# A change to a kernel

A Trainium2 kernel in raw Bass. Each change is traced through the code before it is run; then its result is given, and at the end why.

## The inputs

From the reference program:

~~~python
D_MODEL = 1024
BATCH = 1
SEQ = 512
DEPTH = 2
CHUNK = 64
N_MIXERS = 4
RMS_EPS = 1e-6
A_HEADS = 16
A_HEAD_DIM = D_MODEL // A_HEADS
A_WIDTH = A_HEADS * A_HEAD_DIM
A_LEFT_CHUNKS = 8
A_BAND = (A_LEFT_CHUNKS + 1) * CHUNK
A_MAX_REL = 256
A_REL_SIZE = (CHUNK - 1) + A_MAX_REL + 1
SG_FF = 6 * D_MODEL
SG_HALF = SG_FF // 2
SG_GROUPS = 8
SG_WINDOW = 128
GLA_HEADS = 4
GLA_KEY_WIDTH = D_MODEL // 2
GLA_VALUE_WIDTH = D_MODEL
GLA_DK = GLA_KEY_WIDTH // GLA_HEADS
GLA_DV = GLA_VALUE_WIDTH // GLA_HEADS
GLA_GATE_RANK = 16
GLA_TAU = 16.0
GLA_IN_WIDTH = 2 * GLA_KEY_WIDTH + 2 * GLA_VALUE_WIDTH + GLA_GATE_RANK
SB_HEADS = 16
SB_HEAD_DIM = D_MODEL // SB_HEADS
SB_WIDTH = SB_HEADS * SB_HEAD_DIM
SB_BLOCK = 128
FFN_HIDDEN = 4 * D_MODEL
DEPTH_2 = 1
ATTN_WIDTH = 512
N_HEADS = 8
HEAD_DIM = 64
N_KV_GROUPS = 2
HEADS_PER_GROUP = N_HEADS // N_KV_GROUPS
KV_WIDTH = N_KV_GROUPS * HEAD_DIM
CMP_LEN = 32
CMP_STRIDE = 16
CMP_HIDDEN = 256
SEL_BLOCK = 64
SEL_TOPN = 16
def setup_inputs(seed=0):
    out = dict(first_inputs(seed))
    for name, value in second_inputs(seed + 1).items():
        if name != "x":
            out[name + "_2"] = value
    return out
def setup_inputs(seed=0):
    import zlib
    import numpy as np
    out = dict(_drawn_inputs(seed))
    spreads = {}
    factors = {'norm_mix': 3.529,
     'a_q_gain': 8.0,
     'a_k_gain': 8.0,
     'a_rel_bias': 3.118,
     'b_v_gain': 6.637,
     'b_b_s': 5.618,
     'b_ada_2': 8.0,
     'norm_g_2': 8.0,
     'q_norm_g_2': 8.0,
     'k_cmp_norm_g_2': 21.679,
     'k_slc_norm_g_2': 8.0,
     'k_win_norm_g_2': 8.0,
     'cmp_pos_k_2': 8.0,
     'cmp_pos_v_2': 8.0,
     'cmp_w1_k_2': 6.278,
     'cmp_w2_k_2': 6.613,
     'ssm_a_re_2': 64.0,
     'ssm_a_im_2': 64.0,
     'ssm_log_dt_2': 64.0,
     'ssm_b_re_2': 64.0,
     'ssm_b_im_2': 64.0,
     'ssm_c_re_2': 64.0,
     'ssm_c_im_2': 64.0,
     'glu_w_2': 3.521,
     'glu_b_2': 200.0}
    for name, (base, spread) in spreads.items():
        noise = np.random.default_rng([zlib.crc32(name.encode()), seed]).standard_normal(out[name].shape)
        drawn = base * np.exp(spread * noise) if base else spread * noise
        out[name] = __import__('jax').numpy.asarray(drawn.astype(out[name].dtype))
    for name, factor in factors.items():
        out[name] = (out[name] * factor).astype(out[name].dtype)
    return out
~~~

## The kernel

This version passes the check below. Parts that the changes do not touch are left out, as marked.

~~~python
import concourse.bass as bass
from concourse import mybir
from concourse.alu_op_type import AluOpType as ALU
from contextlib import ExitStack
import math
F32 = mybir.dt.float32
F32R = mybir.dt.float32r
ACT = mybir.ActivationFunctionType
AX = mybir.AxisListType
P = 128
T = 512
D = 1024
KT = D // P
TT = T // P
HT = T // 2
# ... lines 16 to 30 left out
S_FFN1 = S_BUO + N_BUO
S_HQ = S_FFN1 + N_FFN
S_HKV = S_HQ + 2
# ... lines 34 to 41 stand in the diff
ADA2_TILES = 24
N_ADA = 2 * ADA_TILES + ADA2_TILES
ADA_FIRST = 12
# ... lines 45 to 47 left out
A_HEADS, HD = 16, 64
SG_HALF, SG_GROUPS = 3072, 8
H_HEADS, H_GROUPS, N_BR = 8, 2, 3
CMP_N, CMP_PAD = 31, 32
G_ALL, CH, ST, L = 32, 16, 64, 8
NCH = T // L
GB = 8
# ... lines 55 to 60 left out
def program(nc, I, out, tab_d, tz_d):
    ctx = ExitStack()
    with ctx:
        sems = {}
        def sem(name):
            if name not in sems:
                sems[name] = ctx.enter_context(nc.semaphore(name))
            return sems[name]
        def sb(name, shape, dt=F32):
            return ctx.enter_context(nc.sbuf_tensor(name, shape, dt))
        ARENA = nc.sbuf_base + 31 & ~31
        placed = [0]
        def at(name, offset, shape, dt=F32):
            size = 4 * math.prod(shape[1:])
            assert ARENA + offset + size <= nc.sbuf_usable_end, (name, offset, size)
            return nc.alloc_sbuf_tensor_at(name, shape, dt, offset=ARENA + offset)
        def seq(name, shape, dt=F32):
            o = placed[0]
            placed[0] += 4 * math.prod(shape[1:]) + 31 & ~31
            return at(name, o, shape, dt)
        K = 1024
        placed[0] = 109 * K
# ... lines 83 to 94 left out
        ident = seq("ident", [P, P])
# ... lines 96 to 101 left out
        neg_max = seq("neg_max", [P, 8])
        row_sum = seq("row_sum", [P, 8])
        row_inv = seq("row_inv", [P, 8])
# ... lines 105 to 134 left out
        za = at("za", 0, [P, 4, T])
        zs = at("zs", 8 * K, [P, 4, T])
        uT = at("uT", 16 * K, [P, 4, T])
        hq = at("hq", 24 * K, [P, 4, T])
# ... lines 139 to 147 stand in the diff
        h_qr = at("h_qr", 56 * K, [P, TT, 512])
        h_kn = at("h_kn", 64 * K, [P, TT, 256])
# ... lines 150 to 152 left out
        crT = at("crT", 72 * K, [P, 2, T])
        bl_hi = at("bl_hi", 76 * K, [P, 16, 2 * CMP_PAD], F32R)
# ... lines 155 to 167 stand in the diff
        kg_b = seq("kg_b", [P, 4, HD])
        wg = seq("wg", [P, KT, 24])
# ... lines 170 to 175 stand in the diff
        kcsq = seq("kcsq", [CMP_PAD, H_GROUPS, HD])
# ... lines 177 to 184 stand in the diff
        s5_tab = seq("s5_tab", [P, TAB_W])
        PAR = ["xr", "th", "kk", "r1", "sn", "cs", "h2", "nr", "d2", "fr", "fs", "t1", "t2", "t3", "er", "ei"]
        par = {x: seq("s5_" + x, [P, GB]) for x in PAR}
# ... lines 188 to 207 left out
        def tables(tile):
            cut = parts(tile, TAB)
            return {name: v if name == "r8" else v.rearrange("p (g n) -> p g n", g=GB) for name, v in cut.items()}
        s5_i = parts(s5_in, dict(ar=GB, ai=GB, dt=GB, Bo=GB * CH, Bx=GB * CH, Co=GB * CH, Cx=GB * CH, sgn=2))
        s5_i = {n: v.rearrange("p (g c) -> p g c", c=CH) if n[0] in "BC" else v for n, v in s5_i.items()}
# ... lines 213 to 219 stand in the diff
        v_b = at("v_b", 44 * K, [P, GB, NCH])
        v_c = at("v_c", 90 * K, [P, GB, NCH])
        wst = at("wst", 88 * K, [P, GB, NCH])
# ... lines 223 to 230 left out
        ps = [ctx.enter_context(nc.psum_tensor(f"ps{b}", [P, 512], F32)) for b in range(8)]
        block = ctx.enter_context(nc.Block())
        class Count:
# ... lines 234 to 238 left out
            def add(self, name, n=1):
                self.at[name] = self.at.get(name, 0) + n
                return self(name)
            def base(self, name):
# ... lines 243 to 252 left out
        def ps_of(c):
            return ps[c.base("bank") % 8]
        def wait(eng, name, value):
            if not isinstance(value, int) or value > 0:
# ... lines 257 to 263 stand in the diff
                self.starts, self.uses = starts, uses
            def use(self, s):
                return self.starts.index(s) if s in self.starts else None
            def copy(self, s):
# ... lines 268 to 276 stand in the diff
            for i in range(4):
                sp.dma_start(ada_first[:, q * i:q * (i + 1), :], I["ada"][q * i:q * (i + 1)].rearrange("k p d -> p k d"))\
# ... lines 279 to 294 left out
        def _(gp):
            for s in range(2):
                gp.dma_start(cond[:, s, :], I["c"][s:s + 1, :].to_broadcast([P, D])).then_inc(sem("c_in"), 16)
# ... lines 298 to 305 left out
            gp.wait_ge(sem("acc_free"), 4 + 4 * len(A_WALK))
# ... lines 307 to 313 left out
            def s5_tables(layer):
# ... lines 315 to 318 left out
                for b in range(2):
# ... lines 320 to 330 left out
                    gp.wait_ge(sem("tab_done"), blk + 1)
                    gp.dma_start(tab_d[blk], s5_tab[:]).then_inc(sem("s5_stored"), 16)
                    ada(k + per + middle + 2, k + 2 * per + (0 if b else 2))
            gp.wait_ge(sem("slab_used"), S_FFN0)
            s5_tables(0)
            gp.wait_ge(sem("slab_used"), S_BV)
            gp.wait_ge(sem("s5_stored"), 16 * (L + 1) * 2)
            gp.dma_start(b_ws[:], I["b_ws"]).then_inc(sem("bws_in"), 16)
            gp.dma_start(b_bs[:], I["b_bs"][0:1].to_broadcast([P, SG_GROUPS, P])).then_inc(sem("bws_in"), 16)
            ada(64, 2 * ADA_TILES)
            gp.wait_ge(sem("slab_used"), S_FFN1)
            s5_tables(1)
            gp.wait_ge(sem("ada_used"), N_ADA)
            gp.wait_ge(sem("s5_stored"), 16 * (L + 1) * NBLK)
            small = [("h_cmask", h_cmask), ("h_flag", h_flag), ("cos", cos), ("sin", sin), ("qg_b", qg_b), ("kg_b", kg_b),
                     ("wg", wg), ("posT", posT), ("w2c", w2c), ("kcg_b", kcg_b), ("h_mask", h_mask), ("glu_b", glu_b)]
            for name, tile in small:
# ... lines 348 to 356 stand in the diff
                gp.dma_start(Tz[b % 2][:], tz_d[b]).then_inc(sem(f"tab_in{b % 2}"), 16)
        @block.tensor
        def _(pe):
            c = Count()
            mm = nc.tensor.matmul
            def bank(full=False):
                wait(pe, "acc_free", c("bank", -7))
                b = ps_of(c)
                c.add("bank")
                return b
# ... lines 367 to 371 left out
            def slab_t(x, nk=KT, tiles=2, ready=None, first=True, final=True, after=None, banks=None, n=T):
                s = c.base("slab") % 2
                wait(pe, "lo_done", c("slab", 1))
                for m in range(tiles):
                    b = banks[m] if banks else bank()
                    for k in range(nk):
                        if ready and m == 0:
                            pe.wait_ge(sem(ready[0]), c(ready[1], k + 1))
                        cols = slice((k * tiles + m) * P, (k * tiles + m + 1) * P)
                        last = three(b[:, 0:n], (w_hi[s][:, cols], w_lo[s][:, cols]), (x[0](k), x[1](k)),
                                     first and k == 0, final and k == nk - 1)
                    last.then_inc(sem("slab_used" if m == tiles - 1 else "acc_full"), 1)
                    if after:
                        after(m)
                if ready:
                    c.add(ready[1], nk)
                c.add("slab")
            def tile_of(hi, lo):
                return (lambda k: hi[:, k, :]), (lambda k: lo[:, k, :])
            H = tile_of(h_hi, h_lo)
            def panel_natural():
                bs = [bank() for _ in range(TT)]
                for half in range(2):
                    s = c.base("slab") % 2
                    wait(pe, "lo_done", c("slab", 1))
                    for t in range(TT):
                        ts = slice(t * P, (t + 1) * P)
# ... lines 399 to 410 left out
            def sums(half):
# ... lines 412 to 415 left out
                for t in range(2):
                    ts = slice(HT * half + t * P, HT * half + (t + 1) * P)
# ... lines 418 to 420 left out
            def spread(half):
                n, _, b = norm_banks[half]
                pe.wait_ge(sem("acc_free"), n)
# ... lines 424 to 434 left out
            def half_tiles(x, half, ready, beside):
                for j in range(2):
                    s = (c.base("slab") + j) % 2
                    wait(pe, "lo_done", c("slab", 1 + j))
                    for m in range(2):
                        b = bank()
                        for k in range(KT):
                            ready(k)
                            cols, ts = slice((k * 2 + m) * P, (k * 2 + m + 1) * P), slice(HT * half, HT * half + HT)
# ... lines 444 to 497 left out
            def transposes(src, signal, parts=P):
                b, col = bank(), 0
                for a in src:
                    w = a.shape[0]
                    last = nc.tensor.transpose(b[0:a.shape[-1], col:col + w], a, ident[0:w, 0:w])
                    col += w
                last.then_inc(sem(signal), 1)
# ... lines 505 to 536 left out
            def side(plan, s, pair):
                u = plan.use(s)
                if u is None:
                    return
                sl = c.base("slab") % 2
                if plan.slab(s):
                    wait(pe, "lo_done", c("slab", 1))
                wait(pe, "side_free", base[0])
                base[0] += 1
                for k in range(KT):
                    o, w, x, move = pair(u, k, sl)
                    last = three(o, w, x, k == 0, k == KT - 1, weights_move=move)
                last.then_inc(sem("slab_used" if u % plan.uses == plan.uses - 1 else "acc_full"), 1)
                if u % plan.uses == plan.uses - 1:
                    c.add("slab")
# ... lines 552 to 602 left out
            pe.wait_ge(sem("acc_free"), c("bank"))
            def score_a(u):
                h, it = u
# ... lines 606 to 609 left out
                    pe.wait_ge(sem("side_free"), 2 * TT)
# ... lines 611 to 652 left out
            transposes([gT[:, t * P:(t + 1) * P] for t in range(TT)], "gates_turned")
            slab_t(H)
# ... lines 655 to 665 stand in the diff
                for half in range(2):
                    s = c.base("slab") % 2
                    wait(pe, "lo_done", c("slab", 1))
# ... lines 669 to 674 left out
                def turn(m, kind=kind):
                    if m == 0:
                        pe.wait_ge(sem("hT_copied"), kind + 1)
# ... lines 678 to 712 stand in the diff
                    src = [uT[:, b, :].rearrange("p (n j) -> p j n", j=L)[:, 4 * part + j, :] for j in range(4)]
                else:
                    src = [U[:, g, :] for g in range(8)]
                col = 0
                for a in src:
                    w = a.shape[0]
# ... lines 719 to 726 stand in the diff
            def states(blk):
                t = tables(s5_t[blk % 2])
# ... lines 729 to 759 left out
        def _(act):
            c = Count()
            A = nc.scalar.activation
            def split():
                n = c.base("split")
                if c.reg is None and n >= N_SLABS:
                    return
                s = n % 2
                act.wait_ge(sem(f"raw_in{s}"), (c("split", -s) if c.reg is None else c("split", -s)) * 8 + 16)
                wait(act, "slab_used", c("split", -1))
                A(w_hi[s][:], w_raw[:, s, :], ACT.Copy).then_inc(sem("hi_done"), 1)
                c.add("split")
            def full(m, tiles=2):
# ... lines 773 to 779 left out
            def skip_t(tiles=2):
                split()
                c.add("full", tiles - 1)
                c.add("bank", tiles)
                c.add("slab")
# ... lines 785 to 803 left out
            def square(o, half):
                act.wait_ge(sem("acc_free"), c("bank"))
                i = o if half is None else o + 3 * half
                ts = slice(0, T) if half is None else slice(HT * half, HT * half + HT)
# ... lines 808 to 845 left out
            SHIFT = 0, 24, 48, 72, 96
# ... lines 847 to 853 left out
                        act.wait_ge(sem("acc_free"), c("bank"))
# ... lines 855 to 861 left out
            def side(plan, s, place):
                if plan.slab(s):
                    split()
                u = plan.copy(s)
                if u is not None:
                    if u % plan.uses == plan.uses - 1:
                        c.add("slab")
                        act.wait_ge(sem("slab_used"), c("slab"))
                    else:
                        act.wait_ge(sem("acc_full"), c.add("full"))
                    o = place(u)
                    A(o, ps[7][:, 0:o.shape[-1]], ACT.Copy).then_inc(sem("side_free"), 1)
            def u_copy(b, part):
                act.wait_ge(sem("u_full"), 3 * b + part + 1)
                if part < 2:
                    o = U[:, :, 64 * part:64 * part + 64].rearrange("n g (j c) -> n j g c", c=CH)
                    A(o, ps[7][0:NCH, :].rearrange("n (j g c) -> n j g c", j=4, g=8), ACT.Copy).then_inc(sem("side_free"), 1)
                else:
                    A(UT[:, GB * b:GB * b + GB, :], ps[7][:].rearrange("p (g n) -> p g n", n=NCH), ACT.Copy).then_inc(sem("side_free"), 1)
# ... lines 881 to 966 left out
                act.wait_ge(sem("acc_free"), c("bank", -behind))
                A(hid_hi[:, g % 4, ts], relu2[:, g % 2, 0:HT], ACT.Copy).then_inc(sem("hid_hi_done"), 1)
            def high(g, behind):
                act.wait_ge(sem("acc_free"), c("bank", -behind))
# ... lines 971 to 992 left out
                        act.wait_ge(sem("acc_free"), c("bank"))
# ... lines 994 to 1023 left out
                        act.wait_ge(sem("acc_free"), c("bank"))
# ... lines 1025 to 1045 left out
            A(rstd[:, 0:16], stat[:, 0:16], ACT.Sqrt, bias=eps[:], scale=1.0 / HD).then_inc(sem("h_std"), 1)
# ... lines 1047 to 1051 left out
            A(h_gts[:], h_gts[:], ACT.Sigmoid).then_inc(sem("gts_done"), 1)
            c.add("bank", 10)
            for kind in range(2):
# ... lines 1055 to 1057 left out
                c.add("bank", 2)
                skip_t()
                act.wait_ge(sem("hdn_copied"), kind + 1)
# ... lines 1061 to 1077 stand in the diff
                    act.wait_ge(sem("y_mm"), 2 * blk + q + 1)
                    o = y_nat[blk // 2][:, blk % 2, :, 64 * q:64 * q + 64].rearrange("n i (g c) -> n g i c", c=CH)
                    A(o, ps_of(c)[0:NCH, :].rearrange("n (g i c) -> n g i c", g=4, i=L), ACT.Gelu_apprx_tanh).then_inc(sem("yn_gelu"), 1)
                    c.add("bank")
            for ct in range(4):
                act.wait_ge(sem("yt_done"), ct + 1)
                A(y_hi[:, ct, :], yT[:, ct, :], ACT.Copy).then_inc(sem("y_hi_done"), 1)
                c.add("bank")
            split()
            for m in range(4):
                b = full(m, 4)
                if m >= 2:
                    act.wait_ge(sem("acc_free"), c("bank", -2))
                A(sg_t[:, m % 2, :], b[:], ACT.Sigmoid, bias=glu_b[:, m:m + 1]).then_inc(sem("sg_done"), 1)
                act.wait_ge(sem("mx_done"), m + 1)
                A(h_hi[:, 4 + m, :], mx_t[:, m % 2, :], ACT.Copy).then_inc(sem("mix_hi"), 1)
# ... lines 1094 to 1097 left out
        def _(dve):
            c = Count()
            V = nc.vector
            tt, ts_, stt, cp = V.tensor_tensor, V.tensor_scalar, V.scalar_tensor_tensor, V.tensor_copy
            def step(ins, *more):
                for i in (ins, *more):
                    i.then_inc(sem("dve_step"), 1)
                    c.add("step")
                dve.wait_ge(sem("dve_step"), c("step"))
            def split():
                n = c.base("split")
                if c.reg is None and n >= N_SLABS:
                    return
                s = n % 2
                dve.wait_ge(sem("hi_done"), c("split", 1))
                tt(w_lo[s][:], w_raw[:, s, :], w_hi[s][:].bitcast(F32), ALU.subtract).then_inc(sem("lo_done"), 1)
                c.add("split")
            def full(m, tiles=2):
# ... lines 1116 to 1122 left out
            def free(ins, n=1):
                ins.then_inc(sem("acc_free"), n)
            def freed():
                dve.wait_ge(sem("acc_free"), c("bank"))
            def ada(n, which):
                for _ in range(n):
# ... lines 1129 to 1135 left out
                    V.tensor_tensor_reduce(out=w, in0=w, in1=cond[:, which, :], scale=1.0, scalar=0.0, op0=ALU.mult, op1=ALU.add,
                                           accum_out=mod_s[:, o:o + 1]).then_inc(sem("ada_used"), 1)
# ... lines 1138 to 1155 left out
            def add_square(o, half=None):
                n, i = c.base("tails") - 1, o + 3 * (half or 0)
                ts = slice(0, T) if half is None else slice(HT * half, HT * half + HT)
# ... lines 1159 to 1161 left out
            def residual_half(g, o, half):
                b = full(o % 2 if half else 0)
                ts = slice(HT * half, HT * half + HT)
# ... lines 1165 to 1192 left out
            SHIFT = 0, 24, 48, 72, 96
# ... lines 1194 to 1598 left out
            def half(tile, k, between=lambda: None):
                split()
                for m in range(2):
                    b = full(m)
                    free(cp(tile[:, 2 * k + m, :], b[:]))
                    if m == 0:
                        between()
                c.add("slab")
            def blocks(kind):
                ins = []
# ... lines 1609 to 1618 left out
            def split_blocks(kind):
                step(cp(bl_hi[:], bl[:]))
                tt(bl_lo[:], bl[:], bl_hi[:].bitcast(F32), ALU.subtract).then_inc(sem("bl_done"), 1)
                dve.wait_ge(sem("bl_done"), kind + 1)
            half(crT, 0)
            dve.wait_ge(sem("gates_turned"), 1)
            free(cp(h_gts[:], ps_of(c)[:, 0:TT * 24].rearrange("p (t n) -> p t n", n=24)))
# ... lines 1626 to 1642 stand in the diff
                c.add("slab")
                if kind == 0:
# ... lines 1645 to 1651 left out
                V.engine_nop().then_inc(sem("hT_copied"), 1)
                if kind == 0:
                    split_blocks(1)
                def turned():
                    dve.wait_ge(sem("hT_turned"), kind + 1)
                    free(cp(hdn[:, kind, :, :], ps_of(c)[:, 0:4 * CMP_PAD].rearrange("p (m n) -> p m n", m=2)))
# ... lines 1658 to 1705 stand in the diff
                    if i >= 2:
                        dve.wait_ge(sem("hx_done"), i - 1)
                    tt(h_gate[:, i % 2, :], ps_of(c)[:], za[:, i, :], ALU.mult).then_inc(sem("hxo_gated"), 1)
                    c.add("bank")
                if i:
                    dve.wait_ge(sem("hxo_hi"), i)
                    free(V.engine_nop())
                    tt(o_lo[:, i - 1, :], h_gate[:, (i - 1) % 2, :], o_hi[:, i - 1, :].bitcast(F32), ALU.subtract).then_inc(sem("hx_done"), 1)
# ... lines 1714 to 1719 left out
            for blk in range(NBLK):
# ... lines 1721 to 1738 left out
                tt(v_b[:, :, 1:], wst[:, :, 0:NCH - 1], t["Ei"][:, :, 0:NCH - 1], ALU.mult).then_inc(sem("st_done"), 1)
            y_free(NBLK - 1)
            for ct in range(4):
                dve.wait_ge(sem("yt_full"), ct + 1)
                cp(yT[:, ct, :].rearrange("p (n i) -> p i n", i=L), ps_of(c)[:].rearrange("p (i n) -> p i n", n=NCH)).then_inc(sem("yt_done"), 1)
                dve.wait_ge(sem("yt_done"), ct + 1)
                free(V.engine_nop())
                c.add("bank")
# ... lines 1747 to 1752 stand in the diff
                if m >= 2:
                    dve.wait_ge(sem("mix_lo"), m - 1)
                free(tt(mx_t[:, m % 2, :], sg_t[:, m % 2, :], yT[:, m, :], ALU.mult))
                freed()
                tt(mx_t[:, m % 2, :], mx_t[:, m % 2, :], zs[:, m, :], ALU.mult).then_inc(sem("mx_done"), 1)
                dve.wait_ge(sem("mix_hi"), m + 1)
                tt(h_lo[:, 4 + m, :], mx_t[:, m % 2, :], h_hi[:, 4 + m, :].bitcast(F32), ALU.subtract).then_inc(sem("mix_lo"), 1)
            c.add("slab")
            for s in range(4):
                split()
                for m in range(2):
                    o = 2 * s + m
                    b = full(m)
                    stt(xT[:, o, :], b[:], mod[:, 112 + o:113 + o], xT[:, o, :], ALU.mult, ALU.add).then_inc(sem("x_final"), 1)
# ... lines 1767 to 1769 left out
def kernel(**inputs):
# ... lines 1771 to 1776 left out
        K, N = w.shape
        return w.reshape(K // 512, 4, 128, N // 512, 512).transpose(3, 0, 2, 1, 4).reshape(-1, 128, SLAB)
    def transposed(w):
        K, N = w.shape
        return w.reshape(8, 128, N // 256, 256).transpose(2, 1, 0, 3).reshape(-1, 128, SLAB)
    def down(w, parts):
        return [transposed(x) for x in np.split(w, parts, axis=0)]
# ... lines 1784 to 1792 left out
    q, kcr, vcr, ksl, vsl, kwn, vwn, z_a, g_br, u, z_s = (w[:, cols[i]:cols[i + 1]] for i in range(11))
    heads = lambda m, n: m.reshape(m.shape[0], 8, n)[:, order].reshape(m.shape[0], 8 * n)
    w_out = a["w_out_2"][0]
# ... lines 1796 to 1807 stand in the diff
    A = {"slabs": slabs, "ada": np.concatenate([ada(a["ada_w"][0]), ada(a["ada_w"][1]), ada(a["w_ada_2"][0])]),
         "xT": a["x"][0].T.reshape(KT, 128, T).transpose(1, 0, 2), "ident": np.eye(128),
# ... lines 1810 to 1812 left out
         "aqk_g": np.stack([np.tile(a["a_q_gain"][0], 2), np.tile(a["a_k_gain"][0], 2)], 1),
         "bv_g": col(a["b_v_gain"][0]), "c": np.concatenate([a["c"], a["c_2"]])}
    p, y = np.arange(128)[:, None], np.arange(T)[None, :]
    bias = a["a_rel_bias"][0][:, np.clip(p - y + 384, -63, 256) + 63]
# ... lines 1817 to 1822 left out
    A["h_cmask"] = tiles(np.where(np.arange(CMP_PAD)[None, :] * 16 + 31 <= t[:, None], 0.0, -BIG))
    A["h_cmask"][:, :, CMP_N] = -BIG
    A["h_flag"] = tiles((t >= 31)[:, None])[:, :, 0]
# ... lines 1826 to 1838 left out
    half = np.repeat([-1.0, 1.0], 64)
# ... lines 1840 to 1851 left out
    arrays, I = {}, {}
# ... lines 1853 to 1855 left out
        I[name] = nc.dram_tensor(f"in_{name}", v.shape, F32, kind="ExternalInput").ap()
# ... lines 1857 to 1863 left out
~~~

## The check

Each version is built for the chip and then run in the instruction-level simulator with its race detector on. The run must end, and the outputs must be finite and agree with the reference within bounds. A version can fail by a data race, a semaphore race, a deadlock, NaN or inf, wrong values, a read of memory that it has not written, or a refusal by the build. The simulator fills memory that was never written with NaN and refuses most reads of bytes that still belong to an earlier tile.

## Change 1, to the kernel above

~~~diff
--- before.py
+++ after.py
@@ -34,8 +34,8 @@
 S_HCR = S_HKV + 2
 S_HCK = S_HCR + 2
 S_HCV = S_HCK + 3
-S_HU = S_HCV + 4
-S_HGLU = S_HU + 2
+S_HZ = S_HCV + 3
+S_HGLU = S_HZ + 3
 S_HOUT = S_HGLU + 1
 N_SLABS = S_HOUT + 4
 ADA_TILES = 48
@@ -139,9 +139,8 @@
         hqr = at("hqr", 32 * K, [P, 4, T])
         hk = at("hk", 40 * K, [P, 2, T])
         hv = at("hv", 44 * K, [P, TT, 256])
-        h_p = at("h_p", 48 * K, [P, 4, T])
-        h_pt = at("h_pt", 56 * K, [P, 3, T])
-        h_s = at("h_s", 62 * K, [P, 3, T])
+        h_p = at("h_p", 48 * K, [P, 5, T])
+        h_pt = at("h_pt", 58 * K, [P, 3, T])
         h_o = at("h_o", 72 * K, [P, TT, 512])
         h_qn = at("h_qn", 48 * K, [P, TT, 512])
         h_sq = at("h_sq", 56 * K, [P, TT, 512])
@@ -155,13 +154,17 @@
         bl_lo = at("bl_lo", 80 * K, [P, 16, 2 * CMP_PAD], F32R)
         bl = at("bl", 84 * K, [P, 16, 2 * CMP_PAD])
         h_mask = at("h_mask", 88 * K, [P, T])
+        c_s = at("c_s", 90 * K, [P, TT * H_GROUPS * CMP_PAD])
+        c_pt = at("c_pt", 91 * K, [P, 2, P])
+        vblk = at("vblk", 92 * K, [P, 4, HD])
         placed[0] = 93 * K
         h_cmask = seq("h_cmask", [P, TT, CMP_PAD])
         h_gts = seq("h_gts", [P, TT, N_BR * H_HEADS])
         h_flag = seq("h_flag", [P, TT])
-        kcT = seq("kcT", [P, CMP_PAD])
-        vc = seq("vc", [CMP_PAD, H_GROUPS, HD])
-        wbr = seq("wbr", [P, 4])
+        kblk = seq("kblk", [P, H_GROUPS * CMP_PAD])
+        c_m = seq("c_m", [P, TT, H_GROUPS])
+        c_w = seq("c_w", [P, TT, H_GROUPS])
+        h_w = seq("h_w", [P, 2, 2, H_GROUPS])
         cos = seq("cos", [P, TT, 32])
         sin = seq("sin", [P, TT, 32])
         qg_b = seq("qg_b", [P, HD])
@@ -170,6 +173,7 @@
         wg_hi = seq("wg_hi", [P, KT, 24], F32R)
         wg_lo = seq("wg_lo", [P, KT, 24], F32R)
         posT = seq("posT", [P, 2, 32])
+        c_t = at("c_t", placed[0], [P, TT * H_GROUPS, HD])
         w2c = seq("w2c", [P, 2, 2, HD])
         hdn = seq("hdn", [P, 2, 2, 2 * CMP_PAD])
         kcn = seq("kcn", [CMP_PAD, H_GROUPS, HD])
@@ -177,8 +181,10 @@
         kcg_b = seq("kcg_b", [CMP_PAD, HD])
         kst = seq("kst", [CMP_PAD, 4])
         glu_b = seq("glu_b", [P, 4])
+        U = at("U", placed[0], [NCH, GB, L * CH])
         gT = seq("gT", [N_BR * H_HEADS, T])
         hT = seq("hT", [2 * CMP_PAD, 2, 256])
+        h_q4 = seq("h_q4", [P, 4, HD])
         assert placed[0] <= 109 * K, placed
         placed[0] = 44 * K
         s5_in = seq("s5_in", [P, S5_IN])
@@ -213,7 +219,6 @@
         tab = tables(s5_tab)
         s5_t = at("s5_t0", 125 * K, [P, TAB_W]), at("s5_t1", 16 * K, [P, TAB_W])
         Tz = at("Tz0", 125 * K + 4 * TAB_W, [P, GB, L * CH]), at("Tz1", 16 * K + 4 * TAB_W, [P, GB, L * CH])
-        U = at("U", 68 * K, [NCH, GB, L * CH])
         UT = at("UT", 80 * K, [P, G_ALL, NCH])
         y_nat = at("y_nat0", 0, [NCH, 2, L, P]), at("y_nat1", 72 * K, [NCH, 2, L, P])
         v_a = at("v_a", 42 * K, [P, GB, NCH])
@@ -257,7 +262,7 @@
                 eng.wait_ge(sem(name), value)
         A_WALK = [("p", 0), ("p", 1), ("x", 0), ("p", 2), ("x", 1), ("p", 3), ("x", 2), ("v", 0), ("x", 3)]
         UNITS_A = [(h, it) for h in range(A_HEADS) for it in range(TT)]
-        UNITS_H = [(i, g, it, br) for i in range(4) for g in range(H_GROUPS) for it in range(TT) for br in range(N_BR)]
+        UNITS_H = [(i, it, br, g) for i in range(4) for it in range(TT) for br in (1, 2) for g in range(H_GROUPS)]
         NUA, NUH = len(UNITS_A), len(UNITS_H)
         class Side:
             def __init__(self, starts, uses):
@@ -268,9 +273,16 @@
                 return self.use(s - 1)
             def slab(self, s):
                 return s in self.starts[::self.uses]
-        SIDE_A, SIDE_H = Side([4 * u for u in range(2 * TT)], TT), Side([22 * u for u in range(4)], 2)
-        U_STEPS = {start + d: (b, part) for b, start in enumerate(SIDE_H.starts) for part, d in enumerate((4, 8, 12))}
-        U_USES = len(U_STEPS)
+        SIDE_A, SIDE_H = Side([4 * u for u in range(2 * TT)], TT), Side([1, 11, 22, 33, 44, 55], 2)
+        KCT_STEP = 4
+        U_STEPS = {step: (n // 3, n % 3) for n, step in enumerate((15, 16, 17, 19, 20, 21, 24, 25, 26, 28, 29, 30))}
+        CMP_STEPS = {step: (n // 3, n % 3) for n, step in enumerate((6, 9, 13, 23, 27, 31, 35, 38, 41, 46, 50, 57))}
+        CMP_ADD = {16 * i + 22: i for i in range(4)}
+        ZA_STEP = SIDE_H.starts[1] + 2
+        H_USES = sorted([*SIDE_H.starts, KCT_STEP, *U_STEPS, *CMP_STEPS])
+        H_READ = len(SIDE_A.starts) + 1 + H_USES.index(SIDE_H.starts[-1]) + 1
+        ZA_READ = len(SIDE_A.starts) + 1 + H_USES.index(SIDE_H.starts[1]) + 1
+        SIDE_ALL = len(SIDE_A.starts) + 1 + len(H_USES)
         @block.sync
         def _(sp):
             q = ADA_FIRST // 4
@@ -348,9 +360,9 @@
                 gp.dma_start(tile[:], I[name]).then_inc(sem("h_in"), 16)
             for b in range(NBLK):
                 if b == 0:
-                    gp.wait_ge(sem("side_free"), len(SIDE_A.starts) + len(SIDE_H.starts) + U_USES)
+                    gp.wait_ge(sem("side_free"), H_READ)
                 elif b == 1:
-                    gp.wait_ge(sem("ho_done"), NUH)
+                    gp.wait_ge(sem("h_added"), 4)
                 else:
                     gp.wait_ge(sem("y_mm"), 2 * (b - 1))
                 gp.dma_start(s5_t[b % 2][:], tab_d[b]).then_inc(sem(f"tab_in{b % 2}"), 16)
@@ -655,11 +667,11 @@
             pe.wait_ge(sem("hq_done"), 1)
             for i in range(4):
                 transposes([h_qn[:, t, i * P:(i + 1) * P] for t in range(TT)], "hx_full")
-            for i in range(4):
-                transposes([h_qr[:, t, i * P:(i + 1) * P] for t in range(TT)], "hx_full")
             pe.wait_ge(sem("hk_done"), 1)
             for i in range(2):
                 transposes([h_kr[:, t, i * P:(i + 1) * P] for t in range(TT)], "hx_full")
+            for i in range(4):
+                transposes([h_qr[:, t, i * P:(i + 1) * P] for t in range(TT)], "hx_full")
             for kind in range(2):
                 pe.wait_ge(sem("bl_done"), kind + 1)
                 b = bank()
@@ -678,35 +690,20 @@
                         transposes([hT[:, kind, j * P:(j + 1) * P] for j in range(2)], "hT_turned")
                 slab_t(H, after=turn)
             pe.wait_ge(sem("hdn_done"), 2)
-            b = bank()
+            pe.wait_ge(sem("acc_free"), c("bank"))
+            wait(pe, "side_free", base[0])
+            base[0] += 1
             for kind in range(2):
                 for g in range(H_GROUPS):
                     for m in range(2):
                         col = (kind * 2 + g) * HD
-                        last = mm(b[0:CMP_PAD, col:col + HD], hdn[:, kind, m, g * CMP_PAD:(g + 1) * CMP_PAD], w2c[:, kind, m, :],
+                        last = mm(ps[7][0:CMP_PAD, col:col + HD], hdn[:, kind, m, g * CMP_PAD:(g + 1) * CMP_PAD], w2c[:, kind, m, :],
                                   start=m == 0, stop=m == 1)
             last.then_inc(sem("kc_full"), 1)
-            slab_t(H)
-            pe.wait_ge(sem("kcn_done"), 1)
-            transposes([kcn[:].rearrange("n g d -> n (g d)")], "kct_full")
-            pe.wait_ge(sem("acc_free"), c("bank"))
-            def score_h(u):
-                i, g, it, br = u
-                r, ts = slice(HD * g, HD * g + HD), slice(it * P, (it + 1) * P)
-                if br == 0:
-                    return hq[r, i, ts], kcT[r, :], CMP_PAD
-                return hqr[r, i, ts], hk[r, br - 1, 0:P * (it + 1)], P * (it + 1)
-            def value_h(u, j):
-                i, g, it, br = u
-                return vc[:, g, :] if br == 0 else hv[:, j, (br - 1) * P + g * HD:(br - 1) * P + (g + 1) * HD]
             def pair_h(u, k, sl):
                 cols = slice((2 * k + u % 2) * P, (2 * k + u % 2 + 1) * P)
                 return ps[7][:], (w_hi[sl][:, cols], w_lo[sl][:, cols]), (h_hi[:, k, :], h_lo[:, k, :]), False
-            def beside_h(s):
-                side(SIDE_H, s, pair_h)
-                if s not in U_STEPS:
-                    return
-                b, part = U_STEPS[s]
+            def turn_u(b, part):
                 pe.wait_ge(sem("side_free"), base[0])
                 base[0] += 1
                 if part < 2:
@@ -719,8 +716,63 @@
                     last = nc.tensor.transpose(ps[7][0:a.shape[-1], col:col + w], a, ident[0:w, 0:w])
                     col += w
                 last.then_inc(sem("u_full"), 1)
-            attention(UNITS_H, score_h, value_h, "h", beside_h)
-            pe.wait_ge(sem("ho_done"), NUH)
+            def compressed(i, part):
+                pe.wait_ge(sem("side_free"), base[0])
+                base[0] += 1
+                if part == 0:
+                    for it in range(TT):
+                        last = mm(ps[7][:, 64 * it:64 * it + 64], hq[:, i, it * P:(it + 1) * P], kblk[:], start=True, stop=True)
+                    last.then_inc(sem("c_full"), 1)
+                elif part == 1:
+                    pe.wait_ge(sem("c_exp"), i + 1)
+                    for h in range(2):
+                        last = nc.tensor.transpose(ps[7][:, h * P:(h + 1) * P], c_s[:, h * P:(h + 1) * P], ident[:])
+                    last.then_inc(sem("c_turned"), 1)
+                else:
+                    for h in range(2):
+                        last = mm(ps[7][:, 256 * h:256 * h + 256], c_pt[:, h, :], vblk[:], start=True, stop=True)
+                    last.then_inc(sem("c_out"), 1)
+            for s in range(NUH + 4):
+                if s < NUH and s % 2 == 0:
+                    i, it, br, _ = UNITS_H[s]
+                    n, ts = P * (it + 1), slice(it * P, (it + 1) * P)
+                    if s >= 2:
+                        pe.wait_ge(sem("hs_done"), s - 1)
+                    for g in range(H_GROUPS):
+                        r = slice(HD * g, HD * g + HD)
+                        last = mm(ps[(s + g) % 3][:, 0:n], hqr[r, i, ts], hk[r, br - 1, 0:n], start=True, stop=True)
+                    last.then_inc(sem("hs_full"), 1)
+                u = s - 3
+                if 0 <= u < NUH:
+                    n = P * (UNITS_H[u][1] + 1)
+                    pe.wait_ge(sem("hp_ready"), u + 1)
+                    if u >= 2:
+                        pe.wait_ge(sem("hpt_ready"), u - 1)
+                    for j in range(0, n, P):
+                        last = nc.tensor.transpose(ps[3 + u % 2][:, j:j + P], h_p[:, u % 5, j:j + P], ident[:])
+                    last.then_inc(sem("ht_full"), 1)
+                u = s - 4
+                if 0 <= u < NUH:
+                    i, it, br, g = UNITS_H[u]
+                    pe.wait_ge(sem("hpt_ready"), u + 1)
+                    if u % 4 == 0 and u >= 8:
+                        pe.wait_ge(sem("ho_done"), u // 4 - 1)
+                    o, vc = ps[5 + u // 4 % 2][:, (u % 4) * HD:(u % 4 + 1) * HD], slice((br - 1) * P + g * HD, (br - 1) * P + (g + 1) * HD)
+                    for j in range(it + 1):
+                        last = mm(o, h_pt[:, u % 3, j * P:(j + 1) * P], hv[:, j, vc], start=j == 0, stop=j == it)
+                    last.then_inc(sem("ho_full"), 1)
+                side(SIDE_H, s, pair_h)
+                if s == KCT_STEP:
+                    pe.wait_ge(sem("kcn_done"), 1)
+                    pe.wait_ge(sem("side_free"), base[0])
+                    base[0] += 1
+                    nc.tensor.transpose(ps[7][:, 0:CMP_PAD], kcn[:].rearrange("n g d -> n (g d)"), ident[0:CMP_PAD, 0:CMP_PAD])\
+                      .then_inc(sem("kct_full"), 1)
+                if s in U_STEPS:
+                    turn_u(*U_STEPS[s])
+                if s in CMP_STEPS:
+                    compressed(*CMP_STEPS[s])
+            pe.wait_ge(sem("h_added"), 4)
             for i in range(4):
                 transposes([h_o[:, t, i * P:(i + 1) * P] for t in range(TT)], "hxo_full")
             pe.wait_ge(sem("side_free"), base[0])
@@ -1061,17 +1113,44 @@
                 A(hdn[:, kind, :, :], hdn[:, kind, :, :], ACT.Gelu_apprx_tanh).then_inc(sem("hdn_done"), 1)
             act.wait_ge(sem("kc_red"), 1)
             A(kst[:, 0:2], kst[:, 0:2], ACT.Sqrt, bias=eps[0:CMP_PAD, :], scale=1.0 / HD).then_inc(sem("kc_std"), 1)
-            skip_t()
-            c.add("bank", 2)
-            act.wait_ge(sem("z_copied"), 1)
-            A(za[:], za[:], ACT.Silu).then_inc(sem("z_done"), 1)
-            A(zs[:], zs[:], ACT.Silu).then_inc(sem("z_done"), 1)
-            attention(UNITS_H, lambda u: CMP_PAD if u[3] == 0 else P * (u[2] + 1), "h", SIDE_H,
-                      lambda u: uT[:, u, :])
+            def place_z(u):
+                return za[:, 2 + u, :] if u < 2 else zs[:, u - 2, :]
+            for s in range(NUH + 3):
+                side(SIDE_H, s, place_z)
+                if s - 1 in U_STEPS:
+                    u_copy(*U_STEPS[s - 1])
+                if s - 1 in CMP_STEPS and CMP_STEPS[s - 1][1] == 1:
+                    i = CMP_STEPS[s - 1][0]
+                    act.wait_ge(sem("c_turned"), i + 1)
+                    if i:
+                        act.wait_ge(sem("c_out"), i)
+                    A(c_pt[:].rearrange("p a b -> p (a b)"), ps[7][:, 0:256], ACT.Copy).then_inc(sem("side_free"), 1)
+                if s - 2 in CMP_STEPS and CMP_STEPS[s - 2][1] == 0:
+                    act.wait_ge(sem("c_sub"), CMP_STEPS[s - 2][0] + 1)
+                    A(c_s[:], c_s[:], ACT.Exp).then_inc(sem("c_exp"), 1)
+                if s == ZA_STEP:
+                    act.wait_ge(sem("side_free"), ZA_READ)
+                    A(za[:], za[:], ACT.Silu).then_inc(sem("za_done"), 1)
+                u = s - 3
+                if 0 <= u < NUH:
+                    n = P * (UNITS_H[u][1] + 1)
+                    act.wait_ge(sem("ht_full"), u + 1)
+                    if u >= 3:
+                        act.wait_ge(sem("ho_full"), u - 2)
+                    A(h_pt[:, u % 3, 0:n], ps[3 + u % 2][:, 0:n], ACT.Copy).then_inc(sem("hpt_ready"), 1)
+                if s < NUH:
+                    n = P * (UNITS_H[s][1] + 1)
+                    act.wait_ge(sem("hs_done"), s + 1)
+                    if s % 4 == 0 and s >= 8:
+                        act.wait_ge(sem("hw_done"), s // 4 - 1)
+                    A(h_p[:, s % 5, 0:n], h_p[:, s % 5, 0:n], ACT.Exp, bias=neg_max[:, s % 8:s % 8 + 1], scale=-1.0,
+                      accum_out=row_sum[:, s % 8:s % 8 + 1]).then_inc(sem("hp_ready"), 1)
             for i in range(4):
                 act.wait_ge(sem("hxo_gated"), i + 1)
                 A(o_hi[:, i, :], h_gate[:, i % 2, :], ACT.Copy).then_inc(sem("hxo_hi"), 1)
                 c.add("bank")
+            act.wait_ge(sem("side_free"), SIDE_ALL)
+            A(zs[:], zs[:], ACT.Silu).then_inc(sem("zs_done"), 1)
             for blk in range(NBLK):
                 c.add("bank", 2)
                 for q in range(2):
@@ -1626,17 +1705,21 @@
             c.add("bank")
             freed()
             V.engine_nop().then_inc(sem("gates_copied"), 1)
-            step(V.memset(bl[:], 0.0))
+            step(V.memset(bl[:], 0.0), V.memset(kblk[:], 0.0), V.memset(vblk[:], 0.0))
             blocks(0)
             split_blocks(0)
-            half(za, 0)
-            for i in range(8):
+            half(uT, 0)
+            for i in range(4):
                 dve.wait_ge(sem("hx_full"), i + 1)
-                free(ts_((hq if i < 4 else hqr)[:, i % 4, :], ps_of(c)[:], HD ** -0.5, None, ALU.mult))
+                free(ts_(hq[:, i, :], ps_of(c)[:], HD ** -0.5, None, ALU.mult))
                 c.add("bank")
             for i in range(2):
-                dve.wait_ge(sem("hx_full"), 9 + i)
+                dve.wait_ge(sem("hx_full"), 5 + i)
                 free(cp(hk[:, i, :], ps_of(c)[:]))
+                c.add("bank")
+            for i in range(4):
+                dve.wait_ge(sem("hx_full"), 7 + i)
+                free(ts_(hqr[:, i, :], ps_of(c)[:], HD ** -0.5, None, ALU.mult))
                 c.add("bank")
             for kind in range(2):
                 split()
@@ -1658,48 +1741,88 @@
                     c.add("bank")
                     freed()
                     V.engine_nop().then_inc(sem("hdn_copied"), 1)
-                half(za if kind == 0 else zs, 1 - kind, turned)
+                half(uT if kind == 0 else za, 1 - kind, turned)
             dve.wait_ge(sem("kc_full"), 1)
-            b = ps_of(c)
-            c.add("bank")
-            step(cp(kcn[:], b[0:CMP_PAD, 0:2 * HD].rearrange("n (g d) -> n g d", d=HD)),
-                 cp(vc[:], b[0:CMP_PAD, 2 * HD:4 * HD].rearrange("n (g d) -> n g d", d=HD)))
-            free(tt(kcsq[:], kcn[:], kcn[:], ALU.mult))
-            freed()
+            kc = ps[7][0:CMP_PAD, :].rearrange("n (k g d) -> n k g d", k=4, d=HD)
+            step(cp(kcn[:], kc[:, 0, :, :]), *[cp(vblk[CMP_PAD * r:CMP_PAD * (r + 1), r, :], kc[:, 1, r % 2, :]) for r in range(4)])
+            V.engine_nop().then_inc(sem("side_free"), 1)
+            step(tt(kcsq[:], kcn[:], kcn[:], ALU.mult))
             V.tensor_reduce(kst[:, 0:2], kcsq[:], AX.X, ALU.add).then_inc(sem("kc_red"), 1)
-            dve.wait_ge(sem("kc_std"), 1)
-            step(V.reciprocal(kst[:, 2:4], kst[:, 0:2]))
-            step(tt(kcn[:], kcn[:], kst[:, 2:4].unsqueeze(2).to_broadcast([CMP_PAD, 2, HD]), ALU.mult))
-            tt(kcn[:], kcn[:], kcg_b[:].unsqueeze(1).to_broadcast([CMP_PAD, 2, HD]), ALU.mult).then_inc(sem("kcn_done"), 1)
-            half(zs, 1)
-            freed()
-            V.engine_nop().then_inc(sem("z_copied"), 1)
-            dve.wait_ge(sem("kct_full"), 1)
-            free(cp(kcT[:], ps_of(c)[:, 0:CMP_PAD]))
-            c.add("bank")
             dve.wait_ge(sem("gts_done"), 1)
-            def mask_h(u):
-                i, g, it, br = u
-                return h_cmask[:, it, :] if br == 0 else h_mask[:, P * (TT - 1 - it):T]
-            def combine_h(u, unit):
-                i, g, it, br = unit
-                hp = 2 * i + g
-                w = wbr[:, u % 4:u % 4 + 1]
-                step(stt(w, row_inv[:, u % 8:u % 8 + 1], h_flag[:, it:it + 1] if br == 0 else 1.0,
-                         h_gts[:, it, N_BR * hp + br:N_BR * hp + br + 1], ALU.mult, ALU.mult))
-                dve.wait_ge(sem("ho_full"), u + 1)
-                o, p_ = h_o[:, it, hp * HD:(hp + 1) * HD], ps[5 + u % 2][:, 0:HD]
-                if br == 0:
-                    ins = ts_(o, p_, w, None, ALU.mult)
-                else:
-                    dve.wait_ge(sem("ho_done"), u)
-                    ins = stt(o, p_, w, o, ALU.mult, ALU.add)
-                ins.then_inc(sem("ho_done"), 1)
-            attention(UNITS_H, lambda u: CMP_PAD if u[3] == 0 else P * (u[2] + 1), mask_h, combine_h, "h", SIDE_H)
-            c.add("slab", 2)
-            c.add("full", 2)
-            dve.wait_ge(sem("z_done"), 2)
-            dve.wait_ge(sem("ho_done"), NUH)
+            for s in range(NUH + 7):
+                if s < NUH:
+                    it = UNITS_H[s][1]
+                    n = P * (it + 1)
+                    dve.wait_ge(sem("hs_full"), s // 2 + 1)
+                    if s >= 5:
+                        dve.wait_ge(sem("ht_full"), s - 4)
+                    V.tensor_tensor_reduce(out=h_p[:, s % 5, 0:n], in0=ps[s % 3][:, 0:n], in1=h_mask[:, P * (TT - 1 - it):T], scale=-1.0,
+                                           scalar=3e38, op0=ALU.add, op1=ALU.min, accum_out=neg_max[:, s % 8:s % 8 + 1])\
+                     .then_inc(sem("hs_done"), 1)
+                if SIDE_H.slab(s):
+                    split()
+                if s == 2:
+                    dve.wait_ge(sem("kc_std"), 1)
+                    step(V.reciprocal(kst[:, 2:4], kst[:, 0:2]))
+                    step(tt(kcn[:], kcn[:], kst[:, 2:4].unsqueeze(2).to_broadcast([CMP_PAD, 2, HD]), ALU.mult))
+                    tt(kcn[:], kcn[:], kcg_b[:].unsqueeze(1).to_broadcast([CMP_PAD, 2, HD]), ALU.mult).then_inc(sem("kcn_done"), 1)
+                if s == KCT_STEP + 1:
+                    dve.wait_ge(sem("kct_full"), 1)
+                    step(*[cp(kblk[HD * g:HD * g + HD, CMP_PAD * g:CMP_PAD * (g + 1)], ps[7][HD * g:HD * g + HD, 0:CMP_PAD])
+                           for g in range(H_GROUPS)])
+                    V.engine_nop().then_inc(sem("side_free"), 1)
+                if s - 1 in CMP_STEPS:
+                    i, part = CMP_STEPS[s - 1]
+                    cs = c_s[:].rearrange("p (j n) -> p j n", n=CMP_PAD)
+                    cm, cw = c_m[:].rearrange("p t g -> p (t g)"), c_w[:].rearrange("p t g -> p (t g)")
+                    if part == 0:
+                        dve.wait_ge(sem("c_full"), i + 1)
+                        if i:
+                            dve.wait_ge(sem("c_turned"), i)
+                        step(tt(c_s[:].rearrange("p (t g n) -> p t g n", t=TT, n=CMP_PAD),
+                                ps[7][:, 0:256].rearrange("p (t g n) -> p t g n", t=TT, n=CMP_PAD),
+                                h_cmask[:].unsqueeze(2).to_broadcast([P, TT, H_GROUPS, CMP_PAD]), ALU.add))
+                        V.engine_nop().then_inc(sem("side_free"), 1)
+                        step(V.tensor_reduce(cm, cs, AX.X, ALU.max))
+                        tt(cs, cs, cm.unsqueeze(2).to_broadcast([P, TT * H_GROUPS, CMP_PAD]), ALU.subtract).then_inc(sem("c_sub"), 1)
+                    elif part == 1:
+                        dve.wait_ge(sem("c_exp"), i + 1)
+                        step(V.tensor_reduce(cm, cs, AX.X, ALU.add))
+                        step(V.reciprocal(cw, cm))
+                        step(tt(c_w[:], c_w[:], h_flag[:].unsqueeze(2).to_broadcast([P, TT, H_GROUPS]), ALU.mult))
+                        step(tt(c_w[:], c_w[:], h_gts[:, :, 6 * i:6 * i + 6].rearrange("p t (g b) -> p t g b", b=N_BR)[:, :, :, 0], ALU.mult))
+                    else:
+                        dve.wait_ge(sem("c_out"), i + 1)
+                        if i:
+                            dve.wait_ge(sem("h_added"), i)
+                        step(tt(c_t[:], ps[7][:].rearrange("p (j d) -> p j d", d=HD),
+                                cw.unsqueeze(2).to_broadcast([P, TT * H_GROUPS, HD]), ALU.mult))
+                        V.engine_nop().then_inc(sem("side_free"), 1)
+                q = (s - 6) // 4
+                if s >= 6 and s % 4 == 2 and q < NUH // 4:
+                    i, it = UNITS_H[4 * q][0:2]
+                    dve.wait_ge(sem("hp_ready"), 4 * q + 4)
+                    h4 = slice(4 * (q % 2), 4 * (q % 2) + 4)
+                    step(V.reciprocal(row_inv[:, h4], row_sum[:, h4]))
+                    tt(h_w[:, q % 2, :, :], row_inv[:, h4].rearrange("p (b g) -> p b g", g=H_GROUPS),
+                       h_gts[:, it, 6 * i:6 * i + 6].rearrange("p (g b) -> p b g", b=N_BR)[:, 1:N_BR, :], ALU.mult).then_inc(sem("hw_done"), 1)
+                q = (s - 8) // 4
+                if s >= 8 and s % 4 == 0 and q < NUH // 4:
+                    i, it = UNITS_H[4 * q][0:2]
+                    dve.wait_ge(sem("hw_done"), q + 1)
+                    dve.wait_ge(sem("ho_full"), 4 * q + 4)
+                    step(tt(h_q4[:], ps[5 + q % 2][:, 0:256].rearrange("p (j d) -> p j d", d=HD),
+                            h_w[:, q % 2, :, :].rearrange("p b g -> p (b g)").unsqueeze(2).to_broadcast([P, 4, HD]), ALU.mult))
+                    tt(h_o[:, it, i * P:(i + 1) * P].rearrange("p (g d) -> p g d", d=HD), h_q4[:, 0:2, :], h_q4[:, 2:4, :], ALU.add)\
+                      .then_inc(sem("ho_done"), 1)
+                    dve.wait_ge(sem("ho_done"), q + 1)
+                if s in CMP_ADD:
+                    i = CMP_ADD[s]
+                    tt(h_o[:, :, i * P:(i + 1) * P], h_o[:, :, i * P:(i + 1) * P],
+                       c_t[:].rearrange("p (t g) d -> p t (g d)", g=H_GROUPS), ALU.add).then_inc(sem("h_added"), 1)
+            c.add("slab", 3)
+            c.add("full", 3)
+            dve.wait_ge(sem("za_done"), 1)
             for i in range(5):
                 if i < 4:
                     dve.wait_ge(sem("hxo_full"), i + 1)
@@ -1747,6 +1870,7 @@
                 dve.wait_ge(sem("y_hi_done"), ct + 1)
                 tt(y_lo[:, ct, :], yT[:, ct, :], y_hi[:, ct, :].bitcast(F32), ALU.subtract).then_inc(sem("y_lo_done"), 1)
             split()
+            dve.wait_ge(sem("zs_done"), 1)
             for m in range(4):
                 full(m, 4)
                 dve.wait_ge(sem("sg_done"), m + 1)
@@ -1796,12 +1920,12 @@
     w_out = np.concatenate([w_out[:512].reshape(8, 64, D)[order].reshape(512, D), w_out[512:]])
     glu = a["glu_w_2"][0].reshape(4, 128, 512).transpose(1, 0, 2).reshape(1, 128, SLAB)
     a_in = a["a_w_in"][0]
-    za = transposed(heads(z_a, 64))
+    za, us = transposed(heads(z_a, 64)), transposed(u)
     slabs = np.concatenate([natural(a_in[:, :2560]), transposed(a_in[:, 2560:]), transposed(a["a_w_out"][0])] + ffn(0)
                            + [natural(b_in[:, SG_HALF:])] + b_slabs + ffn(1)
                            + [natural(heads(q, 64)), natural(np.concatenate([ksl, kwn, vsl, vwn], 1)),
-                              transposed(np.concatenate([kcr, vcr], 1)), za[:1]] + down(a["cmp_w1_k_2"][0], 2) + [za[1:]]
-                           + down(a["cmp_w1_v_2"][0], 2) + [transposed(z_s), transposed(u), glu, transposed(w_out)])
+                              transposed(np.concatenate([kcr, vcr], 1)), us[:1]] + down(a["cmp_w1_k_2"][0], 2) + [us[1:]]
+                           + down(a["cmp_w1_v_2"][0], 2) + [za, transposed(z_s), glu, transposed(w_out)])
     assert slabs.shape == (N_SLABS, 128, SLAB), slabs.shape
     col = lambda v: v.reshape(-1, 128).T
     ada = lambda m: m.T.reshape(-1, 128, D)
~~~

### Trace

1. Hunks, in order.
 - Slab constants: S_HU is replaced by S_HZ, with the offsets moved.
 - Arena: `h_p` has 5 slots (48K to 58K), `h_pt` moves to 58K, `h_s` is gone.
 - New at 90K to 93K: `c_s`, `c_pt`, `vblk`. New in sequence: `kblk`, `c_m`, `c_w`, `h_w`, `h_q4`. `c_t` lies over w2c and hdn; `U` moves over gT and hT.
 - Plans: UNITS_H keeps br 1 and 2 only; SIDE_H, U_STEPS, CMP_STEPS and CMP_ADD are step tables; gp waits on H_READ and `h_added`.
 - PE: transpose order, kc into ps[7], and an explicit loop over ps[0..7].
 - ACT and DVE: matching loops, with za and zs Silu split.
 - Host: slab order becomes us[0], us[1] first, then za and zs.

2. Space. From 93K: h_cmask 512, h_gts 384, h_flag 32, kblk 256, c_m/c_w/h_w 96, cos/sin 1024, qg_b 256, kg_b 1024, wg with hi and lo 2304, posT 256, w2c 1024, hdn 1024, kcn and kcsq 1024, kcg_b 256, kst and glu_b 64, gT 2048, hT 2048, h_q4 1024. The sum is 14656 against 16384, so the `assert placed[0] <= 109 * K` holds.

3. Overlays. `c_t` is 8·64·4 = 2048 bytes, exactly w2c plus hdn; their last readers are the kc matmuls, and DVE waits `kc_full` before any `c_t` write. `U` is 4096 bytes, exactly gT plus hT; ACT first writes it after `u_full` 1, behind the PE transposes of both. `c_pt` ends at 92K where `vblk` begins. `h_p` ends at 58K where `h_pt` begins. `h_o` covers crT and bl_hi, whose use precedes `kc_full`.

4. Slabs. The host order is cr, us[0], cmp k (2), us[1], cmp v (2), za (2), zs (2), glu. DVE runs `half(uT, 0)`, then uT 1 in kind 0, then `half(za, 0)` in kind 1. The side uses 0 and 1 give za[2], za[3]; uses 2 to 5 give zs[0..3]. There are three splits, at steps 1, 22 and 44, in both ACT and DVE; `c.add("slab", 3)` and `c.add("full", 3)` match PE's three of each. Bank counts drop by four on each engine: PE loses kc, two z tiles and kct; ACT loses skip_t's two and 2; DVE loses the same. The `hx_full` order 1-4, 5-6, 7-10 matches the new PE order.

5. ps[7] chain. H_USES sorted is 1, 4, 6, 9, 11, 13, 15, 16, 17, 19 to 31 without a gap, 33, 35, 38, 41, 44, 46, 50, 55, 57: 31 distinct steps. Could two uses land in one step, or one lack its release? None coincide, and each has one `side_free`: ACT for side, U and part 1; DVE for kct, part 0 and part 2. Before them come eight of A and one for kc, so SIDE_ALL is 40. PE waits `base[0]` before each use, which makes the increments a single ordered chain although two engines issue them. ZA_READ is 8+1+5 = 14, and step 11 is copied at ACT trip 12, before the wait at 13. H_READ covers step 55, the last read of h_hi/h_lo in this loop.

6. Scores. At even s PE writes ps[s%3] and ps[(s+1)%3] after `hs_done` s-1. Unit s-2 was the last user of (s+1)%3 and unit s-3 of s%3, so both are read out. The two matmuls sit in different row groups but in different banks. The single `hs_full` on the second stands on the tensor-engine page of the Trainium skill, which says matmuls finish in program order.

7. Slots. `h_p` s%5: DVE waits `ht_full` s-4, so unit s-5 is transposed. `h_pt` u%3: ACT waits `ho_full` u-2, so unit u-3 is consumed. ps[3+u%2]: PE waits `hpt_ready` u-1, so unit u-2 is copied. `neg_max` s%8 is covered by the same `ht_full`. `row_sum` at s=8 waits `hw_done` 1, the quad in slots 0-3. ps[5], ps[6]: at u=8 PE waits `ho_done` 1, which follows the stepped read of quad 0.

8. Does a cycle form? PE trip s needs DVE trip s-2, ACT exp of trip s-3 and the ACT copy made in trip s-1. ACT trip s-1 needs PE's transpose at s-1 and DVE trip s-1; DVE trip s needs the scores of PE trip s, issued before `side`. At s=22 PE issues scores, DVE reduces unit 22, ACT splits, DVE subtracts, while PE's `lo_done` wait is already met by the split of trip 1; ACT's copy of step 21 comes right after its split. At s=1 odd, unit 1's scores were issued at trip 0. DVE trip 8 needs `ho_full` 4, given in PE trip 7. The last trips: PE s=67 runs unit 63, ACT s=66 copies it, DVE s=68 combines quad 15. No cycle.

9. Compressed branch. For i=0 the PE steps are 6, 9, 13; DVE acts at 7, 10, 14 and ACT exponentiates at 8. For i=2 they are 35, 38, 41, with exp at ACT trip 37, before PE 38 waits `c_exp` 3. Rewriting `c_s` waits `c_turned`, `c_pt` waits `c_out`, `c_t` waits `h_added`. CMP_ADD falls at 22, 38, 54, 70; quads 3, 7, 11, 15 finish at 20, 36, 52, 68. DVE's range ends at 70, so the fourth add happens.

10. Values. `kblk` is block diagonal, so full-row hq gives columns (g, n). `c_s` half h transposes to rows (t, g, n), and `vblk[32r, r]` holds v of g = r%2, giving (t, g, d). Memsets under `step` precede the copies, so no block is unwritten. A row before t=31 has a sum of at least 1 and `h_flag` zero. `h_w` is ordered (b, g), matching the four 64-column blocks of ps[5] or ps[6]; h_q4[0:2]+h_q4[2:4] sums the branches per g. The score reduce stores minus the masked score and takes its minimum; exp with scale -1 and bias neg_max restores x minus max.

11. Operands. DVE ops take one PSUM input at most; GpSimd touches no PSUM. vblk copies start at partitions 0, 32, 64, 96 from a source at 0, with a single input, so the SBUF page's and VectorE page's two-input quadrant warning is not met. All matmul outputs stay within one bank.

12. Handover. `h_added` 4 follows `ho_full` 64 and `c_out` 4, hence all reads of hqr, hk, hv, hq and uT before the load to 16K. If the following `hxo` transposes rotate into ps[7], its last read (DVE trip 58) also precedes `h_added` 4. `zs` Silu waits SIDE_ALL and DVE waits `zs_done` before the glu product. Whether left-out lines still name `h_s` or `S_HU` is not shown.

13. No fault survives. The riskiest new access is the shared ps[7], passed between three engines in 31 uses; `pe.wait_ge(sem("side_free"), base[0])` before each closes it. The forecast is a pass, with the left-out `attention` and bank rotation as the remaining doubt.

Verdict before the run: it passes the check (chance of passing: 77 in 100).

### Result

The version passed the check.

## Why change 1 passed

A near version failed with a data race:

~~~text
PsumBankConflict: PSUM bank conflict (core 0): DVE READ(ps6) and the earlier PE WRITE(ps6) both use PSUM bank 6, partitions 0-31, and nothing orders them: the earlier instruction is PE instruction #7577 and engine DVE is only synchronized with PE instructions through #7573.
Prior Instruction I-9276 :  PE Matmult out=[dt.float32@ps6_set+256:[[512, 128], [1, 64]]] in=[dt.float32@hv_111_set+256:[[1024, 128], [1, 64]], dt.float32@h_pt_113_set+640:[[1536, 128], [1, 128]]] start_tensor_calc=False stop_tensor_calc=True tile_size=(128, 128) tile_position=(0, 0)  update:S[ho_full]++1
[cut]
~~~

From that version to this one (the hunks that bear on the fault; 4 others are left out):

~~~diff
--- before.py
+++ after.py
@@ -758,5 +758,5 @@
                     if u % 4 == 0 and u >= 8:
                         pe.wait_ge(sem("ho_done"), u // 4 - 1)
-                    o, vc = ps[6][:, (u % 8) * HD:(u % 8 + 1) * HD], slice((br - 1) * P + g * HD, (br - 1) * P + (g + 1) * HD)
+                    o, vc = ps[5 + u // 4 % 2][:, (u % 4) * HD:(u % 4 + 1) * HD], slice((br - 1) * P + g * HD, (br - 1) * P + (g + 1) * HD)
                     for j in range(it + 1):
                         last = mm(o, h_pt[:, u % 3, j * P:(j + 1) * P], hv[:, j, vc], start=j == 0, stop=j == it)
@@ -1812,5 +1812,5 @@
                     dve.wait_ge(sem("hw_done"), q + 1)
                     dve.wait_ge(sem("ho_full"), 4 * q + 4)
-                    step(tt(h_q4[:], ps[6][:, 256 * (q % 2):256 * (q % 2) + 256].rearrange("p (j d) -> p j d", d=HD),
+                    step(tt(h_q4[:], ps[5 + q % 2][:, 0:256].rearrange("p (j d) -> p j d", d=HD),
                             h_w[:, q % 2, :, :].rearrange("p b g -> p (b g)").unsqueeze(2).to_broadcast([P, 4, HD]), ALU.mult))
                     tt(h_o[:, it, i * P:(i + 1) * P].rearrange("p (g d) -> p g d", d=HD), h_q4[:, 0:2, :], h_q4[:, 2:4, :], ALU.add)\
~~~

The place that the near version broke is the output accumulator. PE starts the value matmuls of quad q+1 while DVE may still be reading quad q, because the first `ho_done` wait comes at `u >= 8`, two quads later.

The line that keeps it right is `o, vc = ps[5 + u // 4 % 2][:, (u % 4) * HD:...]`, matched by DVE's `ps[5 + q % 2][:, 0:256]`. Neighbouring quads use different banks. When quad q+2 returns to a bank, `pe.wait_ge(sem("ho_done"), u // 4 - 1)` has ordered it after the stepped read of quad q.

The near version kept the same waits but put both quads into halves of `ps[6]`. Its message names a PE write at `ps6_set+256`, with `h_pt` at +640 and `hv` at +256. These offsets fit unit 4 (u % 8 = 4, slot 1, j = 1), the first unit of quad 1; unit 52, the first of quad 13, has the same offsets. DVE's wait `ho_full` 4q+4 covers no unit past the quad that it reads, so the DVE read is that of `h_q4` for the quad before, 0 or 12.

Disjoint columns do not help. The PSUM page states that two engines on the same bank and quadrant at once collide whatever the address, and the message applies this to partitions 0-31. On a chip the near version would risk that collision (not run).

The trace in hindsight. The forecast was right. Step 11 credits the two-input quadrant warning to the SBUF page as well, which does not carry it; it stands on the VectorE page, and the step's conclusion holds. Step 7 decided it: "ps[5], ps[6]: at u=8 PE waits `ho_done` 1" closes the reuse of a bank, though it does not spell out that the neighbouring quad must sit in the other bank. Step 13 ranked shared ps[7] as riskiest; the near run shows the output bank was the spot that broke. Recounted: 14656 bytes, 31 side uses, SIDE_ALL 40, ZA_READ 14, and the combine trips 20, 36, 52, 68 all agree. The pass settles, for the simulator, step 12's doubt about the bank rotation for `hxo`, and step 13's doubt about `attention`; those rested on lines not printed.

To carry over. When a PSUM accumulator is double-buffered between PE and a DVE reader, check that the two buffers lie in different banks, not in halves of one, unless a wait orders each write after the other half's read.
